# A change to a kernel

A Trainium2 kernel in raw Bass. Each change is traced through the code before it is run; then its result is given, and at the end why.

## The inputs

From the reference program:

~~~python
D_MODEL = 1024
BATCH = 1
SEQ = 512
DEPTH = 1
DEC_BATCH = 8
DEC_SEQ = 4
PAST_LEN = 4096
PAGE_SIZE = 128
EPS = 1e-6
CONV_W = 4
RG_WIDTH = D_MODEL
RG_BLOCKS = 8
RG_BLOCK_W = RG_WIDTH // RG_BLOCKS
RG_C = 8.0
SSD_INNER = 2 * D_MODEL
SSD_HEADDIM = 64
SSD_HEADS = SSD_INNER // SSD_HEADDIM
SSD_GROUPS = 4
SSD_STATE = 128
SSD_GN = SSD_GROUPS * SSD_STATE
SSD_CONV_DIM = SSD_INNER + 2 * SSD_GN
SSD_CHUNK = 128
PEER_HEADS = 8
PEER_NKEYS = 128
PEER_EXPERTS = PEER_NKEYS * PEER_NKEYS
PEER_KEY_DIM = 256
PEER_HALF = PEER_KEY_DIM // 2
PEER_TOPK = 16
PEER_BLOCK = 128
IN_SIZES = (RG_WIDTH, RG_WIDTH, SSD_INNER, SSD_CONV_DIM, SSD_HEADS, 2 * D_MODEL)
IN_WIDTH = sum(IN_SIZES)
IN_SPLITS = [int(v) for v in np.cumsum(IN_SIZES)[:-1]]
kernel_name = 'hawk_ssd_peer_hybrid_step'
~~~

The reference program's inputs, by name, type and shape:

~~~text
x_prompt: float32 [1, 512, 1024]
x_sample: float32 [8, 4, 1024]
state_rg_h: float32 [1, 8, 1024]
state_rg_conv: float32 [1, 8, 3, 1024]
state_ssd_h: float32 [1, 8, 32, 64, 128]
state_ssd_conv: float32 [1, 8, 3, 3072]
norm_mix: float32 [1, 1024]
w_in: float32 [1, 1024, 9248]
rg_conv_w: float32 [1, 4, 1024]
rg_conv_b: float32 [1, 1024]
rg_wa: float32 [1, 8, 128, 128]
rg_ba: float32 [1, 1024]
rg_wx: float32 [1, 8, 128, 128]
rg_bx: float32 [1, 1024]
rg_lam: float32 [1, 1024]
w_rg_out: float32 [1, 1024, 1024]
ssd_conv_w: float32 [1, 4, 3072]
ssd_conv_b: float32 [1, 3072]
ssd_dt_bias: float32 [1, 32]
ssd_a_log: float32 [1, 32]
ssd_d: float32 [1, 32]
ssd_norm: float32 [1, 2048]
w_ssd_out: float32 [1, 2048, 1024]
w_out: float32 [1, 1024, 1024]
norm_ffn: float32 [1, 1024]
peer_wq: float32 [1, 1024, 2048]
peer_keys: float32 [1, 8, 2, 128, 128]
peer_u: float32 [1, 16384, 1024]
peer_v: float32 [1, 16384, 1024]
norm_final: float32 [1024]
~~~

## The kernel

This version passes the check below. Parts that the changes do not touch are left out, as marked.

~~~python
from contextlib import ExitStack
import numpy as np
import concourse.bass as bass
from concourse import mybir
F32 = mybir.dt.float32
F32R = mybir.dt.float32r
U32 = mybir.dt.uint32
ALU = mybir.AluOpType
ACT = mybir.ActivationFunctionType
AX_X = mybir.AxisListType.X
P = 128
D_MODEL = 1024
SEQ = 512
DEC_B, DEC_L = 8, 4
DEC = DEC_B * DEC_L
TOK = SEQ + DEC
HALF = TOK // 2
# ... lines 18 to 20 left out
KT = D_MODEL // P
INNER = 2 * D_MODEL
NH, HD, NG, NST = 32, 64, 4, 128
HPG = NH // NG
XB = INNER // P
CONVB = XB + 2 * NG
RGB = D_MODEL // P
CH = 128
NCH = SEQ // CH
TILES = NCH + 1
# ... lines 31 to 33 left out
ROW = 2 * D_MODEL
# ... lines 35 to 41 left out
SAMP0 = PAD + TOK
SEQW = PAD + DEC_L
CBW = SAMP0 + DEC_B * SEQW
CONVN = CBW - PAD
# ... lines 46 to 49 left out
_PARAMS = [("norm_mix", KT), ("norm_ffn", KT), ("ssd_norm", XB), ("ssd_d", XB), ("conv_w", CONVB * CONV_W),
           ("conv_b", CONVB), ("rg_conv_w", RGB * CONV_W), ("rg_conv_b", RGB), ("rg_ba", RGB), ("rg_bx", RGB),
           ("rg_lam", RGB), ("dt_bias", NH), ("a_log", NH)]
# ... lines 53 to 56 left out
_CONSTS = [("ident", P), ("tri", P), ("mneg", P), ("ones", P), ("tri_s", DEC), ("mneg_s", DEC), ("blk_s", DEC),
           ("bcol", DEC_B), ("sel", DEC), ("iota", TOPK)]
# ... lines 59 to 62 left out
class Chain:
    def __init__(self, eng, sem):
        self.eng, self.sem, self.base, self.k, self.it, self.per = eng, sem, 0, 0, None, 0
# ... lines 66 to 69 left out
    def step(self, ins):
        ins.then_inc(self.sem, 1)
        self.k += 1
    def wait(self):
        self.eng.wait_ge(self.sem, self.value())
# ... lines 75 to 84 left out
def hybrid_layer(nc, a):
    with ExitStack() as ctx:
        def sb(name, shape, dt=F32):
            return ctx.enter_context(nc.sbuf_tensor("s_" + name, shape, dt))
        def sem(name):
            return ctx.enter_context(nc.semaphore(name))
        ps = ctx.enter_context(nc.psum_tensor("ps", [P, 8, 512], F32))
        WORK = 16448
# ... lines 93 to 98 left out
        R1 = region("r1", 2 * KT * TOK)
        R2 = region("r2", CONVB * TOK)
        R3 = region("r3", (RINGW + 2) * KT * P)
        R4 = region("r4", WORK)
# ... lines 103 to 110 left out
        def places(region, start, end, **shapes):
            out, at = {}, start
            for name, shape in shapes.items():
                out[name] = view(region, at, *shape)
                at += int(np.prod(shape))
            assert at <= end, (at, end)
            return out
        X = view(R1, 0, KT, TOK)
        HN = view(R1, KT * TOK, KT, TOK)
        wring = view(R3, 0, RINGW, KT, P)
        whi = view(R3, RINGW * KT * P, 2, KT, P)
        XBC = view(R2, 0, CONVB, TOK)
        M = XBC[:, XB:XB + KT, :]
        R = XBC[:, 0:KT, :]
        wax_all = view(R2, KT * TOK, RGB, 2, P)
        keys = view(R2, 2 * KT * TOK - HS * NKEYS, HS, NKEYS)
        X2T = view(R2, 0, TILES, D_MODEL)
        scs = R2[:, XB * TOK:XB * TOK + HS * NKEYS]
        rows = view(R2, XB * TOK + HS * NKEYS, 2, D_MODEL)
        LOW2 = WORK - KT * TOK
        w = places(R4, 0, LOW2, sq=(KT, TOK), cb=(2, CBW), acc=(2, CBW), rs=(TOK,), gate=(2, TOK),
                   yf=(2, TOK), ssq=(TOK,), t=(2, TOK))
        sq, cb, acc, rs, gate, yf, ssq, tt = w.values()
# ... lines 134 to 139 stand in the diff
        rg_tr, rg_ti, rg_a, rg_q, rg_h, rg_g3 = w.values()
        rg_g, rg_g2 = gate, yf
        w = places(R4, 0, WORK, xdt=(INNER,), xs2=(INNER,), xd=(2, XB * CH), hT=(INNER,), bt=(NG * NST,),
                   cbs=(NG, CH), seg=(2, 512), dec=(2, 512), wgt=(2, 512), eas=(512,), yt=(512,))
        xdt, xs2, xd, hT, bt, cbs, seg, dec, wgt, eas, yt = w.values()
        bm = seg
        w = places(R4, 0, WORK - 2 * TOK, SC=(ITERS + 1, 512), H2T=(TILES, D_MODEL), tb=(D_MODEL,))
        SC, H2T, tb = w.values()
        h2s, qs = tb, x2b
        w = places(R2, TILES * D_MODEL, 2 * KT * TOK - HS * NKEYS, s=(2, NKEYS), s2=(2, NKEYS), c=(TOPK * TOPK,),
# ... lines 150 to 158 left out
        hist = sb("hist", [P, CONVB + RGB, DEC_B, PAD])
        rgh0 = sb("rgh0", [P, RGB, DEC_B])
        hist_p = sb("hist_p", [P, CONVB + RGB, PAD])
        rgho = sb("rgho", [P, RGB, 1 + DEC_B])
        DT, DA = sb("DT", [P, TILES, NH]), sb("DA", [P, TILES, NH])
        half_b, ca, ea_log = sb("half_b", [P, 2 * RGB]), sb("ca", [P, RGB]), sb("ea_log", [P, NH])
        nac, el, ed = sb("nac", [P, NH]), sb("el", [P, NH]), sb("ed", [P, NH])
        c_s = sb("c_s", [P, NG, DEC])
# ... lines 167 to 180 left out
        def pcol(name, i, k=None):
            if k is None:
                return pc(name).unsqueeze(2)[:, i, :]
# ... lines 184 to 187 left out
        ident, tri, ones = cc("ident"), cc("tri"), cc("ones")
        def first_pass(i):
            return isinstance(i, int) and i == 0
        def tokens(k, c):
            return XBC[:, k, c * CH:(c + 1) * CH if c < NCH else TOK]
        def halves(v):
            return v.rearrange("p (h t) -> p h t", h=2)
        def outb(p):
            return ps[:, 2 * p:2 * p + 2, 0:HALF]
        def bc(v, n):
            return v.unsqueeze(2).to_broadcast([v.shape[0], v.shape[1], n])
        def bc1(v, n):
            return v.unsqueeze(1).to_broadcast([v.shape[0], n, v.shape[1]])
        def seqs(v):
            return v[:, SAMP0:CBW].rearrange("p (b l) -> p b l", l=SEQW)
# ... lines 203 to 208 stand in the diff
        out_free = [sem("out_free0"), sem("out_free1")]
        dve_s, act_s, pool_s = sem("dve_steps"), sem("act_steps"), sem("pool_steps")
        sq_ready, stat_ready, root_ready, hn_ready = (sem(n) for n in ("sq_ready", "stat_ready", "root_ready", "hn_ready"))
        dt_mm, sp_in, sp_exp, dt_ready, set_ready = (sem(n) for n in ("dt_mm", "sp_in", "sp_exp", "dt_ready", "set_ready"))
        hist_in, conv_done, state_kept, xbc_ready = (sem(n) for n in ("hist_in", "conv_done", "state_kept", "xbc_ready"))
        samp_ready, small_mm, small_sb, cb_mm, cb_sb = (sem(n) for n in ("samp_ready", "small_mm", "small_sb", "cb_mm", "cb_sb"))
        tr_mm, tr_free_x, tr_free_b, ed_ready, xs2_ready = (
            sem(n) for n in ("tr_mm", "tr_free_x", "tr_free_b", "ed_ready", "xs2_ready"))
        ab_mm, seg_ready, dec_ready, wgt_ready, intra_mm = (
            sem(n) for n in ("ab_mm", "seg_ready", "dec_ready", "wgt_ready", "intra_mm"))
        pair_mm, inter_read, intra_read, inter_mm, eas_ready, y_done, s_mm, h_done, xd_ready = (
            sem(n) for n in ("pair_mm", "inter_read", "intra_read", "inter_mm", "eas_ready", "y_done", "s_mm", "h_done", "xd_ready"))
        h0_in, h0_out = [sem("h0_in0"), sem("h0_in1")], [sem("h0_out0"), sem("h0_out1")]
        h0_dec, bm_ready, hT_out, gb_read = sem("h0_decayed"), sem("bm_ready"), sem("hT_out"), sem("gb_read")
        yg_ready, yf_ready, y_hi, y_gated, yg_sq, ssq_ready, m_ready = (
            sem(n) for n in ("yg_ready", "yf_ready", "y_hi", "y_gated", "yg_squared", "ssq_ready", "m_ready"))
        wax_ready, ax_mm, rg_ri, rg_at, rg_arg, rg_root, rg_scanned, g_in, g_u, g_th, r_ready = (
            sem(n) for n in ("wax_ready", "ax_mm", "rg_ri", "rg_at", "rg_arg", "rg_root", "rg_scanned", "g_in", "g_u", "g_th", "r_ready"))
        x2_ready, x2t_mm, x2t_ready, ss_ready, ss_root = (
            sem(n) for n in ("x2_ready", "x2t_mm", "x2t_ready", "ss_ready", "ss_root"))
        q_ready, sc_mm, sc_ready, sc_moved, h2t_ready, h2s_moved = (
            sem(n) for n in ("q_ready", "sc_mm", "sc_ready", "sc_moved", "h2t_ready", "h2s_moved"))
        fv_ready, ex_ready, idx_ready = sem("fv_ready"), sem("ex_ready"), sem("idx_ready")
        gath = [sem(f"gath{i}") for i in range(RING)]
        gl_in, gl_th, w_ready, diag_ready, slot_free, flushed = (
            sem(n) for n in ("gl_in", "gl_th", "w_ready", "diag_ready", "slot_free", "flushed"))
        fin_mm, fin_ready, stored = sem("fin_mm"), sem("fin_ready"), sem("stored")
# ... lines 236 to 242 stand in the diff
            for j in range(RINGW):
                sp.dma_start(wring[:, j], a["wstream"][j]).then_inc(w_full[j], 16)
            sp.dma_start(hist[:], a["hist"]).then_inc(ld_s, 16)
            sp.dma_start(rgh0[:], a["rgh0"]).then_inc(ld_s, 16)
            def refill(i):
                for j in range(RINGW):
                    sp.wait_ge(unit_done, (i - 1) * RINGW + (j + 1))
                    sp.dma_start(wring[:, j], a["wstream"][i * RINGW + j]).then_inc(w_full[j], 16)
            with sp.Fori(1, U_WO // RINGW + 1) as i:
                refill(i)
            sp.wait_ge(unit_done, U_WO)
            sp.dma_start(X, a["x"]).then_inc(ld_x, 16)
            with sp.Fori(U_WO // RINGW + 1, UNITS // RINGW) as i:
                refill(i)
            sp.wait_ge(state_kept, CONVB + RGB)
            sp.wait_ge(r_ready, RGB)
            sp.dma_start(a["hist_s"], hist[:].rearrange("p n b l -> p n (b l)")).then_inc(stored, 16)
            sp.dma_start(a["hist_p"], hist_p[:]).then_inc(stored, 16)
            sp.dma_start(a["rgho"], rgho[:]).then_inc(stored, 16)
            sp.wait_ge(h2t_ready, 1)
            for q in range(4):
                sp.dma_start(H2T[32 * q:32 * q + DEC, TILES - 1, :], h2s[0:DEC, :]).then_inc(h2s_moved, 16)
            sp.wait_ge(sc_ready, HS)
            for q in range(4):
                sp.dma_start(SC[32 * q:32 * q + DEC, ITERS - 1, :],
                             scs[0:DEC, 512 * q:512 * (q + 1)]).then_inc(sc_moved, 16)
            for i in range(TILES):
                sp.wait_ge(fin_ready, i + 1)
                if i < NCH:
                    sp.dma_start(a["y_prompt"][i * CH:(i + 1) * CH, :], X2T[:, i, :]).then_inc(stored, 16)
                else:
                    sp.dma_start(a["y_sample"], X2T[0:DEC, i, :]).then_inc(stored, 16)
            sp.wait_ge(stored, 16 * (3 + TILES))
        @block.tensor
        def _(pe):
            def unit(u, slot, p, rhs, start=True, stop=True):
                pe.wait_ge(w_lo, u + 1)
                w_high, w_low, (x_high, x_low) = whi[:, slot % 2], wring[:, slot], rhs
                for k in range(KT):
                    for t, (wp, xp) in enumerate(((w_high, x_high), (w_high, x_low), (w_low, x_high))):
                        for h in range(2):
                            last = pe.matmul(ps[:, 2 * p + h, 0:HALF], fr(wp[:, k, :]),
                                             fr(xp[:, k, h * HALF:(h + 1) * HALF]),
                                             start=start and k == 0 and t == 0, stop=stop and k == KT - 1 and t == 2)
                last.then_inc(unit_done, 1)
            def plain_section(u0, o0, n_out, rhs):
                if o0 == 0:
                    for j in range(RINGW):
                        if j >= 2:
                            pe.wait_ge(out_free[j % 2], j // 2)
                        unit(u0 + j, j, j % 2, rhs)
                with pe.Fori(1 if o0 == 0 else 0, n_out // RINGW) as i:
# ... lines 295 to 309 stand in the diff
                n = CH if i < NCH else DEC
                for k in range(KT):
                    for t, (xp, wp) in enumerate(((HN, wdt_hi), (X, wdt_hi), (HN, wdt))):
                        last = pe.matmul(ps[0:n, 6, i * NH:(i + 1) * NH], fr(xp[:, k, i * CH:i * CH + n]),
                                         fr(wp[:, k, :]), start=k == 0 and t == 0, stop=k == KT - 1 and t == 2)
            last.then_inc(dt_mm, 1)
            plain_section(U_XBC, O_XBC, CONVB, hn_parts)
            pe.wait_ge(out_free[0], O_Z // 2)
            pe.wait_ge(out_free[1], O_Z // 2)
            pe.wait_ge(dt_ready, 1)
            pe.wait_ge(root_ready, 1)
# ... lines 321 to 326 left out
            pe.wait_ge(xbc_ready, CONVB)
            def ssd_chunk(c, first):
# ... lines 329 to 334 left out
                pe.matmul(ps[:, 5, NH:2 * NH], ones, dac, start=True, stop=True).then_inc(small_mm, 1)
                for g in range(NG):
                    last = pe.matmul(ps[:, 7, g * CH:(g + 1) * CH], tokens(XB + g, c), tokens(XB + NG + g, c),
                                     start=True, stop=True)
                last.then_inc(cb_mm, 1)
                def acum_rows(hb):
                    if not (first and hb < 2):
                        pe.wait_ge(seg_ready, c * 8 + (hb - 1))
                    for k in range(4):
                        h = 4 * hb + k
                        last = pe.matmul(ps[:, hb % 2, k * CH:(k + 1) * CH], dac[:, h:h + 1].to_broadcast([P, P]),
                                         tri, start=True, stop=True)
                    last.then_inc(ab_mm, 1)
                def transposes(b):
# ... lines 349 to 354 left out
                    for k in range(4):
                        last = pe.transpose(ps[:, 6 if b % 2 == 0 else 3, k * CH:(k + 1) * CH], tokens(4 * b + k, c), ident)
                    last.then_inc(tr_mm, 1)
                def decay_sums(g):
                    if not (first and g == 0):
                        pe.wait_ge(eas_ready, c * NG + g)
                    for k in range(4):
                        last = pair_sums(dac, 4 * g + k, k * CH, CH, tri)
                    last.then_inc(pair_mm, 1)
                def inter(g):
# ... lines 365 to 372 left out
                    for k in range(4):
                        pr = 4 * g + k
                        last = pe.matmul(ps[:, 3, k * CH:(k + 1) * CH], hT[:, pr * P:(pr + 1) * P],
                                         tokens(XB + NG + g, c), start=True, stop=True)
                    last.then_inc(inter_mm, 1)
                def intra(hb):
# ... lines 379 to 381 left out
                    for k in range(4):
                        h = 4 * hb + k
                        o, pr = (h % 2) * HD, (h % HPG) // 2
                        last = pe.matmul(ps[o:o + HD, 2, pr * CH:(pr + 1) * CH], xdt[:, h * HD:(h + 1) * HD],
                                         wgt[:, hb % 2, k * CH:(k + 1) * CH], start=True, stop=True)
# ... lines 387 to 416 left out
            n = DEC
# ... lines 418 to 428 left out
            pe.matmul(ps[:, 5, 2 * NH:(2 + DEC_B) * NH], ones[0:n, :], dam[0:n].rearrange("p b h -> p (b h)"),
# ... lines 430 to 440 left out
            for b in range(5):
                if b >= 2:
                    pe.wait_ge(tr_free_x, NCH * 4 + b - 1)
                for k in range(4):
                    last = pe.transpose(ps[0:n, 6 if b % 2 == 0 else 3, k * P:(k + 1) * P], tokens(4 * b + k, NCH), ident)
# ... lines 446 to 477 left out
                    pe.wait_ge(bm_ready, b + 1)
                    pe.wait_ge(h_done, b + NCH * NG)
                    for g in range(NG):
                        last = pe.matmul(ps[:, 4 + g, :], bm[0:n, j, g * NST:(g + 1) * NST],
                                         xs2[0:n, g * 512:(g + 1) * 512], start=True, stop=True)
                    last.then_inc(s_mm, 1)
            for i in range(DEC_B // RINGW):
                sequences(i)
            pe.wait_ge(h_done, NCH * NG + DEC_B)
            pe.wait_ge(y_done, NCH * NG + 1)
# ... lines 488 to 494 stand in the diff
                    pe.wait_ge(out_free[j], i + O_SO // 2)
                    for kk in range(2):
                        unit(i * RINGW + (U_SO + 2 * j + kk), 2 * j + kk, j,
                             (XBC[:, KT * kk:KT * (kk + 1), :], y_low[kk]), start=kk == 0, stop=kk == 1)
            pe.wait_ge(root_ready, 2)
            def rg_products(i, j, first=False):
                for kk in range(2):
                    pe.wait_ge(out_free[kk], i * 2 + (O_RG // 2 + j))
                    unit(i * RINGW + (U_RG + 2 * j + kk), 2 * j + kk, kk, hn_parts)
                pe.wait_ge(wax_ready, i * 2 + (j + 1))
                pe.wait_ge(conv_done, i * 2 + (CONVB + j + 1))
                if not first:
                    pe.wait_ge(rg_ri, i * 4 + 2 * j)
                for m in range(2):
                    for h in range(2):
                        last = pe.matmul(ps[:, 4 + 2 * m + h, 0:HALF], wax[:, j, m, :],
                                         acc[:, j, h * HALF:(h + 1) * HALF], start=True, stop=True)
# ... lines 512 to 514 left out
            with pe.Fori(1, RGB // 2) as i:
                for j in range(2):
                    rg_products(i, j)
            pe.wait_ge(r_ready, RGB)
            with pe.Fori(0, KT // 2) as i:
                for j in range(2):
                    for kk in range(2):
                        pe.wait_ge(out_free[kk], i * 2 + (O_GA // 2 + j))
                        unit(i * RINGW + (U_GA + 2 * j + kk), 2 * j + kk, kk, hn_parts if kk == 0 else (R, r_low))
            pe.wait_ge(m_ready, 2 * KT)
            pe.wait_ge(rg_ri, 2 * RGB)
# ... lines 526 to 545 stand in the diff
                pe.wait_ge(q_ready, q + 1)
                if not first:
                    pe.wait_ge(sc_ready, q - 1)
                for i in range(NCH):
                    pe.matmul(ps[:, 4 + p, i * CH:(i + 1) * CH], qs[:, p, i * CH:(i + 1) * CH], keys[:, q, :],
                              start=True, stop=True)
                pe.matmul(ps[0:DEC, 6 + p, 0:NKEYS], qs[:, p, SEQ:TOK], keys[:, q, :],
                          start=True, stop=True).then_inc(sc_mm, 1)
            def query(i, j, first=False):
                if not first:
# ... lines 556 to 571 left out
            def experts(it):
# ... lines 573 to 576 left out
                for s in range(SLOTS):
                    pe.wait_ge(diag_ready, it * SLOTS + (s + 1))
                    for h in range(2):
                        last = pe.matmul(ps[:, h, :], diag[:, s % 4, :],
                                         ring[s % RING][:, D_MODEL + 512 * h:D_MODEL + 512 * (h + 1)],
# ... lines 582 to 587 left out
            for h in range(2):
                last = pe.matmul(ps[0:DEC, 2 + h, :], cc("sel"), X2T[:, TILES - 1, 512 * h:512 * (h + 1)],
# ... lines 590 to 592 left out
        def _(act):
            ch = Chain(act, act_s)
            def root(src, dst, scale, done):
                act.activation(dst, src, ACT.Sqrt, bias=epst[:, 0:1], scale=scale).then_inc(done, 1)
            def high(u, slot, fills):
                act.wait_ge(w_full[slot], fills * 16)
                act.activation(fr(whi[:, slot % 2]), wring[:, slot], ACT.Copy).then_inc(w_hi, 1)
            def done_and_next(i, u0, c):
                act.wait_ge(unit_done, i * RINGW + (u0 + c + 1))
                if isinstance(i, int) and i * RINGW + u0 + c + 2 >= UNITS:
                    return
                high(i * RINGW + (u0 + c + 2), (c + 2) % RINGW, i + ((u0 + c + 2) // RINGW + 1))
            def normalised_high(count):
                for k in range(KT):
                    act.wait_ge(xn_ready, count * KT + k + 1)
# ... lines 608 to 615 stand in the diff
            high(0, 0, 1)
            high(1, 1, 1)
            normalised_high(0)
            act.wait_ge(ld_c, 32)
            act.activation(ea_log[:], pc("a_log"), ACT.Exp).then_inc(sp_exp, 1)
            act.wait_ge(sp_in, 1)
            act.activation(sp2, sp3, ACT.Exp).then_inc(sp_exp, 1)
            def to_conv(n, p, banks, frees, first=False):
                if not first:
                    act.wait_ge(conv_done, n - 1)
                    act.wait_ge(state_kept, n - 1)
                ch.step(act.activation(halves(cb[:, p, PAD:PAD + TOK]), outb(banks), ACT.Copy))
                act.activation(seqs(cb[:, p, :])[:, :, PAD:SEQW],
                               ps[:, 2 * banks + 1, SEQ - HALF:HALF].rearrange("p (b l) -> p b l", l=DEC_L),
                               ACT.Copy).then_inc(out_free[frees], 1)
            def silu_out(n, p):
                act.wait_ge(conv_done, n + 1)
                act.activation(XBC[:, n, :], acc[:, p, 0:TOK], ACT.Silu).then_inc(xbc_ready, 1)
# ... lines 634 to 641 left out
            with act.Fori(1, CONVB // RINGW) as i:
                for c in range(RINGW):
                    xbc_block(i, c)
            silu_out(CONVB - 1, 1)
            act.wait_ge(state_kept, CONVB)
            def ssd_chunk(c, first):
# ... lines 648 to 650 left out
                act.activation(cbs, ps[:, 7, :].rearrange("p (g t) -> p g t", t=CH), ACT.Copy).then_inc(cb_sb, 1)
# ... lines 652 to 657 left out
                def decays(hb):
# ... lines 659 to 661 left out
                    for k in range(4):
                        last = act.activation(dec[:, hb % 2, k * CH:(k + 1) * CH], seg[:, hb % 2, k * CH:(k + 1) * CH],
# ... lines 664 to 669 left out
                act.activation(bt, ps[:, 6, :], ACT.Copy).then_inc(tr_free_b, 1)
# ... lines 671 to 682 left out
            n = DEC
            act.wait_ge(cb_mm, NCH + 1)
            act.wait_ge(wgt_ready, NCH * 8)
            act.activation(cbs[0:n, 0, 0:NG * n], ps[0:n, 7, 0:NG * n], ACT.Copy).then_inc(cb_sb, 1)
# ... lines 687 to 695 left out
            act.activation(bt[0:n, :], ps[0:n, 6, :], ACT.Copy).then_inc(tr_free_b, 1)
# ... lines 697 to 699 left out
            for b in range(DEC_B):
                j = b % 2
                done_and_next(b // RINGW, U_GB, b % RINGW)
                act.activation(halves(M[:, b, :]), outb(0), ACT.Tanh, scale=0.5).then_inc(gb_read, 1)
# ... lines 704 to 710 left out
            def z_gate(i, c):
# ... lines 712 to 714 left out
                act.activation(halves(gate[:, c % 2, :]), outb(c % 2), ACT.Silu).then_inc(out_free[c % 2], 1)
            def gated_parts(i, c):
# ... lines 717 to 720 left out
                act.activation(acc[:, j, 0:TOK], tt[:, j, :], ACT.Square).then_inc(yg_sq, 1)
                act.wait_ge(yf_ready, i * RINGW + (c + 1))
                act.activation(fr(XBC[:, i * RINGW + c, :]), yf[:, j, :], ACT.Copy).then_inc(y_hi, 1)
# ... lines 724 to 732 left out
            act.wait_ge(stat_ready, 2)
            root(ps[:, 4:6, 0:HALF], halves(rs), 1.0 / INNER, root_ready)
# ... lines 735 to 740 left out
            def rg_block(i, j, first=False):
                b = i * 2 + j
                done_and_next(i, U_RG, 2 * j)
                to_conv(b + CONVB, j, 0, 0)
# ... lines 745 to 747 left out
                act.activation(halves(rg_g[:, j, :]), outb(1), ACT.Copy).then_inc(out_free[1], 1)
                act.wait_ge(out_free[1], b + (O_RG // 2 + 1))
                act.activation(rg_g2[:, j, :], rg_g[:, j, :], ACT.Square).then_inc(g_in, 1)
# ... lines 751 to 753 left out
                act.activation(halves(rg_tr), ps[:, 4:6, 0:HALF], ACT.Tanh, scale=0.5,
                               bias=half_b[:].unsqueeze(2)[:, b, :]).then_inc(rg_ri, 1)
                act.activation(halves(rg_ti), ps[:, 6:8, 0:HALF], ACT.Tanh, scale=0.5,
                               bias=half_b[:, RGB:2 * RGB].unsqueeze(2)[:, b, :]).then_inc(rg_ri, 1)
                cab = ca[:].unsqueeze(2)[:, b, :]
# ... lines 759 to 765 left out
            act.wait_ge(y_gated, XB)
            rg_block(0, 0, True)
            rg_block(0, 1)
            with act.Fori(1, RGB // 2) as i:
                for j in range(2):
                    rg_block(i, j)
            act.wait_ge(r_ready, RGB)
            with act.Fori(0, KT // 2) as i:
                for j in range(2):
                    done_and_next(i, U_GA, 2 * j)
# ... lines 776 to 796 stand in the diff
                    m = CH if i < NCH else DEC
                    if base and i == NCH:
                        act.wait_ge(flushed, ITERS + 1)
                    act.activation(tb[0:m, :], X2T[0:m, i, :], ACT.Square, accum_out=fss[0:m, i:i + 1]).then_inc(ss_ready, 1)
                    act.wait_ge(ss_ready, base + i + 1)
                root(fss[:, 0:TILES], fss[:, TILES:2 * TILES], 1.0 / D_MODEL, ss_root)
            act.wait_ge(x2t_ready, 2 * KT)
            token_norms(0)
            SCv = SC[:, 0:NCH * 4, :].rearrange("p (t r) (k n) -> p t (r k) n", r=4, n=NKEYS)
            scsv = scs.rearrange("p (q n) -> p q n", n=NKEYS)
            def keep_query(i, c):
# ... lines 808 to 810 left out
                act.activation(halves(qs[:, c % 2, :]), outb(c % 2), ACT.Copy).then_inc(q_ready, 1)
            def keep_scores(q, p):
                act.wait_ge(sc_mm, q + 1)
                for i in range(NCH):
                    ch.step(act.activation(SC[:, i * 4:(i + 1) * 4, :].rearrange("p r (k n) -> p (r k) n", n=NKEYS)[:, q, :],
                                           ps[:, 4 + p, i * NKEYS:(i + 1) * NKEYS], ACT.Copy))
                act.activation(scsv[0:DEC, q, :], ps[0:DEC, 6 + p, 0:NKEYS], ACT.Copy).then_inc(sc_ready, 1)
# ... lines 818 to 834 left out
            def groups(it, j):
                for q in range(TOPK // GROUP):
# ... lines 837 to 840 left out
                    for s in range(GROUP):
# ... lines 842 to 844 left out
                        act.activation(diag[:, sl % 4, :], ident, ACT.Copy,
# ... lines 846 to 853 left out
                softmax_exp(it * 2 + 2)
                groups(it, 1)
            act.wait_ge(flushed, ITERS)
            token_norms(TILES)
        @block.gpsimd
        def _(pool):
            ch = Chain(pool, pool_s)
            ch.step(pool.memset(fss[:], 0.0))
            ch.step(pool.memset(cb[:, :, 0:PAD], 0.0))
            pool.memset(epst[:], EPS).then_inc(set_ready, 1)
# ... lines 864 to 876 stand in the diff
                    pool.wait_ge(conv_done, n - 1)
                pool.tensor_copy(seqs(cb[:, p, :])[:, :, 0:PAD], hist[:, n, :, :]).then_inc(hist_in, 1)
                pool.wait_ge(out_free[frees], freed)
                pool.wait_ge(hist_in, n + 1)
                ch.step(pool.tensor_copy(hist_p[:, n, :], cb[:, p, SEQ:PAD + SEQ]))
                pool.tensor_copy(hist[:, n, :, :], seqs(cb[:, p, :])[:, :, DEC_L:SEQW]).then_inc(state_kept, 1)
            def xbc_side(i, c):
                low(i * RINGW + (U_XBC + c + 2), (c + 2) % RINGW)
                conv_side(i * RINGW + c, c % 2, c % 2, i * 2 + (c // 2 + 1), first_pass(i) and c < 2)
            for c in range(RINGW):
                xbc_side(0, c)
            with pool.Fori(1, CONVB // RINGW) as i:
# ... lines 889 to 891 left out
                ch.leave(CONVB // RINGW - 1)
            pool.wait_ge(xbc_ready, CONVB)
            pool.wait_ge(state_kept, CONVB)
            pool.wait_ge(dt_ready, 1)
            pool.memset(hT, 0.0).then_inc(set_ready, 1)
            def skips(c, n):
                if c >= 2:
                    pool.wait_ge(y_done, (c - 1) * NG)
                pool.tensor_tensor(xd[:, c % 2, 0:XB * n].rearrange("p (k t) -> p k t", t=n), XBC[:, 0:XB, c * CH:c * CH + n],
# ... lines 901 to 908 left out
            n = DEC
            skips(0, CH)
            for c in range(NCH):
                state_inputs(c, CH)
                skips(c + 1, CH if c + 1 < NCH else n)
            ch.step(pool.tensor_copy(c_s[:], XBC[:, XB + NG:CONVB, SEQ:TOK]))
# ... lines 915 to 918 left out
            def sequence(i, c, first=False):
# ... lines 920 to 922 left out
                pool.tensor_tensor(bm[0:n, j, :], bt[0:n, :], cc("bcol", n).unsqueeze(2)[:, b, :].to_broadcast([n, NG * NST]),
# ... lines 924 to 932 left out
            def y_lows(half, i):
                for c in range(RINGW):
# ... lines 935 to 937 left out
                    pool.tensor_tensor(fr(y_low[half][:, i * RINGW + c, :]), yf[:, c % 2, :], fr(XBC[:, n, :]),
                                       ALU.subtract).then_inc(y_gated, 1)
# ... lines 940 to 949 left out
            def rg_side(i, j, first=False):
# ... lines 951 to 955 left out
                conv_side(b + CONVB, j, 0, b + (O_RG // 2 + 1))
                low(i * RINGW + (U_RG + 2 * j + 3), (2 * j + 3) % RINGW)
            rg_side(0, 0, True)
            rg_side(0, 1, True)
            with pool.Fori(1, RGB // 2) as i:
                ch.enter(i - 1, 2)
                for j in range(2):
                    rg_side(i, j)
                ch.leave(RGB // 2 - 1)
            lows(U_GA, U_WO)
# ... lines 966 to 972 stand in the diff
            low(UNITS - 1, RINGW - 1)
            def gathers(it, j):
                pool.wait_ge(idx_ready, it * 2 + (j + 1))
                for s in range(TOPK):
                    sl = j * TOPK + s
                    if isinstance(it, int) and sl == 2:
                        pool.wait_ge(unit_done, UNITS)
                    if not (isinstance(it, int) and sl < RING):
                        pool.wait_ge(slot_free, it * SLOTS + (sl - RING + 1))
                        pool.nop(nofuse=True)
# ... lines 983 to 989 left out
            with pool.Fori(1, ITERS) as it:
                gathers(it, 0)
                gathers(it, 1)
        @block.vector
        def _(dve):
            ch = Chain(dve, dve_s)
            def normalise(count):
                gain = "norm_mix" if count == 1 else "norm_ffn"
                dve.wait_ge(root_ready, 1 if count == 1 else 3)
                ch.link(dve.reciprocal(rs, rs))
# ... lines 1000 to 1005 stand in the diff
            ch.link(dve.tensor_copy(fr(wdt_hi), wdt))
            ch.step(dve.tensor_tensor(fr(wdt), wdt, fr(wdt_hi), ALU.subtract))
            normalise(1)
            dve.wait_ge(dt_mm, 1)
            ch.wait()
            nt = NCH * NH
            ch.step(dve.tensor_tensor(sp1[:, 0:nt].rearrange("p (t h) -> p t h", h=NH),
                                      ps[:, 6, 0:nt].rearrange("p (t h) -> p t h", h=NH), bc1(pc("dt_bias"), NCH), ALU.add))
            ch.step(dve.tensor_tensor(sp1[0:DEC, nt:nt + NH], ps[0:DEC, 6, nt:nt + NH], pc("dt_bias")[0:DEC, :], ALU.add))
            ch.link(dve.tensor_scalar(sp1[:, nt + NH:168], pc("rg_lam"), -1.0, None, ALU.mult))
# ... lines 1016 to 1034 left out
            ch.step(dve.tensor_scalar(half_b[:, 0:RGB], pc("rg_ba"), 0.5, None, ALU.mult))
            dve.tensor_scalar(half_b[:, RGB:2 * RGB], pc("rg_bx"), 0.5, None, ALU.mult).then_inc(dt_ready, 1)
            def conv(n, p, frees, freed, weights, bias, blk, guard):
# ... lines 1038 to 1042 left out
                ch.link(dve.tensor_scalar(o, row[:, PAD:CBW], pcol(weights, blk, PAD), pcol(bias, blk), ALU.mult, ALU.add))
# ... lines 1044 to 1046 left out
                dve.tensor_copy(acc[:, p, SEQ:TOK].rearrange("p (b l) -> p b l", l=DEC_L),
# ... lines 1048 to 1050 left out
            with dve.Fori(1, CONVB // 2) as i:
# ... lines 1052 to 1055 left out
                ch.leave(CONVB // 2 - 1)
            def ssd_chunk(c, first):
# ... lines 1058 to 1063 left out
                def segments(hb):
# ... lines 1065 to 1067 left out
                    dve.tensor_tensor(seg[:, hb % 2, :].rearrange("p (k t) -> p k t", t=CH),
                                      ps[:, hb % 2, :].rearrange("p (k t) -> p k t", t=CH), bc1(cc("mneg"), 4),
                                      ALU.add).then_inc(seg_ready, 1)
                def weights(hb):
# ... lines 1072 to 1076 left out
                    dve.tensor_tensor(wgt[:, hb % 2, :].rearrange("p (k t) -> p k t", t=CH),
                                      dec[:, hb % 2, :].rearrange("p (k t) -> p k t", t=CH), bc1(cbs[:, hb // 2, :], 4),
# ... lines 1079 to 1093 left out
                for g in range(NG):
# ... lines 1095 to 1110 left out
                    dve.tensor_tensor(XBC[:, 4 * g:4 * g + 4, c * CH:(c + 1) * CH],
                                      yt.rearrange("p (k t) -> p k t", t=CH), xd[:, c % 2, 512 * g:512 * (g + 1)].rearrange("p (k t) -> p k t", t=CH),
# ... lines 1113 to 1118 left out
            dve.wait_ge(state_kept, CONVB)
            dve.wait_ge(xbc_ready, CONVB)
# ... lines 1121 to 1123 left out
            n = DEC
# ... lines 1125 to 1167 left out
            dve.tensor_tensor(XBC[:, 0:XB, SEQ:TOK], yt.rearrange("p (k t) -> p k t", t=n), xd[:, NCH % 2, 0:XB * n].rearrange("p (k t) -> p k t", t=n),
# ... lines 1169 to 1171 left out
            ch.link(dve.memset(ssq, 0.0))
# ... lines 1173 to 1181 left out
            def square_sum(b, j):
                dve.wait_ge(yg_sq, b + 1)
                dve.tensor_tensor(ssq, ssq, acc[:, j, 0:TOK], ALU.add).then_inc(ssq_ready, 1)
# ... lines 1185 to 1193 left out
            dve.wait_ge(root_ready, 2)
            ch.link(dve.reciprocal(rs, rs))
            dve.wait_ge(gb_read, KT)
            with dve.Fori(0, KT // 2) as i:
                for j in range(2):
                    b = i * 2 + j
                    dve.wait_ge(unit_done, i * 4 + (U_SO + 2 * j + 2))
                    dve.scalar_tensor_tensor(out=halves(M[:, b, :]), in0=halves(M[:, b, :]), scalar=1.0, in1=outb(j),
                                             op0=ALU.add, op1=ALU.mult).then_inc(out_free[j], 1)
                    dve.wait_ge(out_free[j], i + (O_SO // 2 + 1))
                    dve.tensor_tensor(M[:, b, :], M[:, b, :], rs, ALU.mult).then_inc(m_ready, 1)
            def rg_conv(b, j, guard):
                conv(b + CONVB, j, 0, b + (O_RG // 2 + 1), "rg_conv_w", "rg_conv_b", b, guard)
# ... lines 1207 to 1214 left out
            def rg_states(b, j):
                dve.wait_ge(conv_done, b + (CONVB + 1))
                ch.link(dve.scalar_tensor_tensor(out=tt[:, 1, :], in0=rg_ti, scalar=1.0, in1=acc[:, j, 0:TOK],
# ... lines 1218 to 1220 left out
                a0 = rg_a[:, SEQ:TOK].rearrange("p (b l) -> p b l", l=DEC_L)[:, :, 0]
                b0 = tt[:, 1, SEQ:TOK].rearrange("p (b l) -> p b l", l=DEC_L)[:, :, 0]
# ... lines 1223 to 1227 left out
                ch.step(dve.tensor_copy(rgho[:, b, 0:1], rg_h[:, SEQ - 1:SEQ]))
                ch.step(dve.tensor_copy(rgho[:, b, 1:1 + DEC_B],
                                        rg_h[:, SEQ:TOK].rearrange("p (b l) -> p b l", l=DEC_L)[:, :, DEC_L - 1]))
# ... lines 1231 to 1233 left out
                ch.link(dve.tensor_scalar(fr(R[:, b, :]), tt[:, 0, :], 1.0, None, ALU.mult))
                dve.tensor_tensor(fr(r_low[:, b, :]), tt[:, 0, :], fr(R[:, b, :]), ALU.subtract).then_inc(r_ready, 1)
# ... lines 1236 to 1243 left out
            with dve.Fori(1, RGB // 2 - 1) as i:
# ... lines 1245 to 1247 left out
                ch.leave(RGB // 2 - 2)
            rg_block(RGB - 2, 0, (ax_mm, RGB - 2))
            rg_arguments(RGB - 1, 1)
            rg_states(RGB - 1, 1)
            dve.wait_ge(r_ready, RGB)
            with dve.Fori(0, KT) as b:
                ch.enter(b, 2)
                dve.wait_ge(out_free[0], b + (O_GA // 2 + 1))
                dve.wait_ge(unit_done, b * 2 + (U_GA + 2))
                dve.scalar_tensor_tensor(out=halves(tt[:, 0, :]), in0=halves(gate[:, 0, :]), scalar=1.0, in1=outb(1),
                                         op0=ALU.add, op1=ALU.mult).then_inc(out_free[1], 1)
                dve.wait_ge(out_free[1], b + (O_GA // 2 + 1))
                ch.link(dve.scalar_tensor_tensor(out=tt[:, 1, :], in0=tt[:, 0, :], scalar=0.5, in1=M[:, b, :],
                                                 op0=ALU.mult, op1=ALU.add))
                ch.link(dve.tensor_scalar(fr(M[:, b, :]), tt[:, 1, :], 1.0, None, ALU.mult))
# ... lines 1263 to 1274 stand in the diff
            normalise(2)
            dve.wait_ge(ss_root, 1)
            dve.wait_ge(ld_rows, 16)
            ch.link(dve.reciprocal(fss[:, TILES:2 * TILES], fss[:, TILES:2 * TILES]))
            for i in range(TILES):
                m = CH if i < NCH else DEC
                last = dve.scalar_tensor_tensor(out=H2T[:, i, :] if i < NCH else h2s[0:m, :], in0=X2T[0:m, i, :],
                                                scalar=fss[0:m, TILES + i:TILES + i + 1], in1=rows[0:m, 0, :],
                                                op0=ALU.mult, op1=ALU.mult)
                if i < NCH:
                    ch.step(last)
# ... lines 1286 to 1289 left out
            def top16(vals, idxs, src, src2):
                apart()
                ch.link(dve.max(vals[:, 0:8], src))
                apart()
                ch.step(dve.max_index(idxs[:, 0:8], vals[:, 0:8], src))
                ch.link(dve.match_replace(src2, vals[:, 0:8], src, LOWEST))
# ... lines 1296 to 1324 left out
            def slots(it, j):
                for q in range(TOPK // GROUP):
                    gi = it * (SLOTS // GROUP) + (j * (TOPK // GROUP) + q + 1)
                    for s in range(GROUP):
# ... lines 1329 to 1331 left out
                        u = ring[sl % RING][:, 0:D_MODEL]
# ... lines 1333 to 1344 left out
            def flush(it, tile):
                dve.wait_ge(slot_free, it * SLOTS + SLOTS if isinstance(it, int) else it * SLOTS)
                y = X2T[:, tile, :].rearrange("p (h d) -> p h d", h=2)
# ... lines 1348 to 1371 left out
            dve.tensor_copy(X2T[0:DEC, NCH, :].rearrange("p (h d) -> p h d", h=2), ps[0:DEC, 2:4, :]).then_inc(flushed, 1)
            dve.wait_ge(ss_root, 2)
            ch.link(dve.reciprocal(fss[:, TILES:2 * TILES], fss[:, TILES:2 * TILES]))
            for i in range(TILES):
                m = CH if i < NCH else DEC
                dve.scalar_tensor_tensor(out=X2T[0:m, i, :], in0=X2T[0:m, i, :], scalar=fss[0:m, TILES + i:TILES + i + 1],
# ... lines 1378 to 1385 left out
def _constants():
# ... lines 1387 to 1390 left out
    i, s = np.arange(P), np.arange(DEC)
    same = s[:, None] // DEC_L == s[None, :] // DEC_L
    put("ident", np.eye(P))
    put("tri", i[:, None] <= i[None, :])
    put("mneg", np.where(i[:, None] <= i[None, :], 0.0, NEG))
    put("ones", np.ones((P, P)))
# ... lines 1397 to 1400 left out
    put("sel", i[:, None] % DEC == s[None, :])
    put("iota", np.broadcast_to(np.arange(TOPK), (P, TOPK)))
    return c
def kernel(**inputs):
# ... lines 1405 to 1407 left out
    x = np.concatenate([g["x_prompt"][0], g["x_sample"].reshape(DEC, D_MODEL)], 0)
    w_in = g["w_in"][0]
    cuts = np.cumsum([0, RGB * P, RGB * P, INNER, CONVB * P, NH, D_MODEL, D_MODEL])
# ... lines 1411 to 1416 left out
    arrays = {
# ... lines 1418 to 1426 left out
        "rows": np.broadcast_to(np.stack([g["norm_ffn"][0], g["norm_final"]]), (P, 2, D_MODEL)),
# ... lines 1428 to 1438 left out
    outs = {"y_prompt": (SEQ, D_MODEL), "y_sample": (DEC, D_MODEL), "hist_s": (P, CONVB + RGB, DEC_B * PAD),
            "hist_p": (P, CONVB + RGB, PAD),
            "rgho": (P, RGB, 1 + DEC_B), "prompt_h": (P, INNER), "sample_h_out": (DEC_B, P, INNER)}
# ... lines 1442 to 1454 left out
    ssd_c, rg_c = hists[:, :CONVB * P], hists[:, CONVB * P:]
    return (
        o["y_prompt"][None], o["y_sample"].reshape(DEC_B, DEC_L, D_MODEL),
# ... lines 1458 to 1462 left out
~~~

## The check

Each version is built for the chip and then run in the instruction-level simulator with its race detector on. The run must end, and the outputs must be finite and agree with the reference within bounds. A version can fail by a data race, a semaphore race, a deadlock, NaN or inf, wrong values, a read of memory that it has not written, or a refusal by the build. The simulator fills memory that was never written with NaN and refuses most reads of bytes that still belong to an earlier tile.

## Change 1, to the kernel above

~~~diff
--- before.py
+++ after.py
@@ -134,6 +134,8 @@
         w = places(R4, LOW2, WORK, sp1=(168,), sp2=(168,), sp3=(168,), sp4=(168,))
         sp1, sp2, sp3, sp4 = w.values()
         x2b = view(R4, WORK - 2 * TOK, 2, TOK)
+        w = places(R4, KT * TOK, LOW2, a=(KT // 2, TOK), other=(4 * CBW - KT // 2 * TOK + TOK,), b=(KT // 2, TOK))
+        sq2 = [w["a" if b < KT // 2 else "b"][:, b % (KT // 2), :] for b in range(KT)]
         y_low = [sq, view(R4, LOW2, KT, TOK)]
         m_low, r_low = y_low
         w = places(R4, 0, KT * TOK, tr=(TOK,), ti=(TOK,), a=(TOK,), q=(TOK,), h=(TOK,), g3=(TOK,))
@@ -203,6 +205,7 @@
         def fr(v):
             return bass.AP(tensor=rounded[v.tensor.name], offset=v.offset, ap=v.ap)
         ld_x, ld_c, ld_s, ld_late, ld_rows = sem("ld_x"), sem("ld_consts"), sem("ld_small"), sem("ld_late"), sem("ld_rows")
+        ld_xp = [sem(f"ld_x_part{i}") for i in range(4)]
         w_full = [sem(f"w_full{i}") for i in range(RINGW)]
         w_hi, w_lo, unit_done = sem("w_hi"), sem("w_lo"), sem("unit_done")
         xn_ready, hn_hi = sem("xn_ready"), sem("hn_hi")
@@ -236,7 +239,8 @@
         block = ctx.enter_context(nc.Block())
         @block.sync
         def _(sp):
-            sp.dma_start(X, a["x"]).then_inc(ld_x, 16)
+            for i in range(4):
+                sp.dma_start(X[:, 2 * i:2 * i + 2, :], a["x"][:, 2 * i:2 * i + 2, :]).then_inc(ld_xp[i], 16)
             sp.dma_start(con[:], a["consts"]).then_inc(ld_c, 16)
             sp.dma_start(par[:], a["params"]).then_inc(ld_c, 16)
             sp.dma_start(wdt, a["wdt"]).then_inc(ld_s, 16)
@@ -295,15 +299,16 @@
                     for j in range(RINGW):
                         pe.wait_ge(out_free[j % 2], i * 2 + (o0 + j) // 2)
                         unit(i * RINGW + (u0 + j), j, j % 2, rhs)
-            def stats(src, n):
-                for k in range(n):
-                    for h in range(2):
-                        last = pe.matmul(ps[:, 4 + h, 0:HALF], ones, src[:, k, h * HALF:(h + 1) * HALF],
-                                         start=k == 0, stop=k == n - 1)
-                last.then_inc(stat_ready, 1)
+            def stats(src, k, n, bank, col):
+                for h in range(2):
+                    last = pe.matmul(ps[:, bank + h, col:col + HALF], ones, src[:, h * HALF:(h + 1) * HALF],
+                                     start=k == 0, stop=k == n - 1)
+                if k == n - 1:
+                    last.then_inc(stat_ready, 1)
             pe.wait_ge(ld_c, 32)
-            pe.wait_ge(sq_ready, 1)
-            stats(sq, KT)
+            for k in range(KT):
+                pe.wait_ge(sq_ready, k // 2 + 1)
+                stats(sq[:, k, :], k, KT, 4, 0)
             pe.wait_ge(hn_ready, KT)
             hn_parts = (HN, X)
             for i in range(TILES):
@@ -488,7 +493,7 @@
             pe.wait_ge(gb_read, KT)
             plain_section(U_Z, O_Z, XB, hn_parts)
             pe.wait_ge(ssq_ready, XB)
-            stats(ssq.unsqueeze(1), 1)
+            stats(ssq, 0, 1, 4, 0)
             pe.wait_ge(y_gated, XB)
             with pe.Fori(0, KT // 2) as i:
                 for j in range(2):
@@ -526,20 +531,24 @@
             def turn(b):
                 p = b % 2
                 pe.wait_ge(x2_ready, b + 1)
-                if b >= 2:
-                    pe.wait_ge(x2t_ready, 2 * b - 2)
+                if b >= 1:
+                    pe.wait_ge(x2t_ready, 2 * b)
                 for i in range(NCH):
-                    pe.transpose(ps[:, 4 + p, i * CH:(i + 1) * CH], x2b[:, p, i * CH:(i + 1) * CH], ident)
-                pe.transpose(ps[0:DEC, 6 + p, 0:P], x2b[:, p, SEQ:TOK], ident).then_inc(x2t_mm, 1)
+                    pe.transpose(ps[:, 4, i * CH:(i + 1) * CH], x2b[:, p, i * CH:(i + 1) * CH], ident)
+                pe.transpose(ps[0:DEC, 5, 0:P], x2b[:, p, SEQ:TOK], ident).then_inc(x2t_mm, 1)
+            def row_squares(b):
+                pe.wait_ge(sq_ready, 4 + b + 1)
+                stats(sq2[b], b, KT, 6, 0)
             for b in range(KT):
                 pe.wait_ge(out_free[b % 2], (O_WO + b) // 2)
                 unit(U_WO + b, b % RINGW, b % 2, (M, m_low))
                 if b >= 1:
                     turn(b - 1)
+                if b >= 2:
+                    row_squares(b - 2)
             turn(KT - 1)
-            pe.wait_ge(sq_ready, 2)
-            pe.wait_ge(x2t_ready, 2 * KT)
-            stats(sq, KT)
+            row_squares(KT - 2)
+            row_squares(KT - 1)
             pe.wait_ge(hn_ready, 2 * KT)
             pe.wait_ge(ld_late, 32)
             def scores(q, p, first=False):
@@ -608,8 +617,9 @@
                     act.activation(fr(HN[:, k, :]), X[:, k, :], ACT.Copy).then_inc(hn_hi, 1)
             for j in range(2):
                 act.dma_start(h0[:, j, :], a["sample_h_in"][j]).then_inc(h0_in[j], 16)
-            act.wait_ge(ld_x, 16)
-            act.activation(sq, X, ACT.Square).then_inc(sq_ready, 1)
+            for i in range(4):
+                act.wait_ge(ld_xp[i], 16)
+                act.activation(sq[:, 2 * i:2 * i + 2, :], X[:, 2 * i:2 * i + 2, :], ACT.Square).then_inc(sq_ready, 1)
             act.wait_ge(set_ready, 1)
             act.wait_ge(stat_ready, 1)
             root(ps[:, 4:6, 0:HALF], halves(rs), 1.0 / D_MODEL, root_ready)
@@ -776,21 +786,22 @@
                     act.wait_ge(m_ready, i * 2 + (j + KT))
                     act.activation(halves(gate[:, 0, :]), outb(0), ACT.Tanh, scale=0.5).then_inc(out_free[0], 1)
                     done_and_next(i, U_GA, 2 * j + 1)
+            act.wait_ge(state_kept, CONVB + RGB)
             act.wait_ge(set_ready, 3)
             for b in range(KT):
                 p = b % 2
                 done_and_next(0, U_WO, b) if b < RINGW else done_and_next(1, U_WO, b - RINGW)
                 act.wait_ge(x2_ready, b + 1)
                 act.activation(X[:, b, :], x2b[:, p, :], ACT.Copy).then_inc(out_free[p], 1)
+                act.activation(sq2[b], x2b[:, p, :], ACT.Square).then_inc(sq_ready, 1)
                 act.wait_ge(x2t_mm, b + 1)
-                act.activation(X2T[:, 0:NCH, b * P:(b + 1) * P], ps[:, 4 + p, :].rearrange("p (t d) -> p t d", d=P),
+                act.activation(X2T[:, 0:NCH, b * P:(b + 1) * P], ps[:, 4, :].rearrange("p (t d) -> p t d", d=P),
                                ACT.Copy).then_inc(x2t_ready, 1)
-                act.activation(X2T[0:DEC, NCH, b * P:(b + 1) * P], ps[0:DEC, 6 + p, 0:P], ACT.Copy).then_inc(x2t_ready, 1)
+                act.activation(X2T[0:DEC, NCH, b * P:(b + 1) * P], ps[0:DEC, 5, 0:P], ACT.Copy).then_inc(x2t_ready, 1)
             act.dma_start(rows, a["rows"]).then_inc(ld_rows, 16)
             act.wait_ge(out_free[1], O_WQ // 2)
-            act.activation(sq, X, ACT.Square).then_inc(sq_ready, 1)
             act.wait_ge(stat_ready, 3)
-            root(ps[:, 4:6, 0:HALF], halves(rs), 1.0 / D_MODEL, root_ready)
+            root(ps[:, 6:8, 0:HALF], halves(rs), 1.0 / D_MODEL, root_ready)
             normalised_high(1)
             def token_norms(base):
                 for i in range(TILES):
@@ -864,13 +875,8 @@
             def low(u, slot):
                 pool.wait_ge(w_hi, u + 1)
                 pool.tensor_tensor(fr(wring[:, slot]), wring[:, slot], fr(whi[:, slot % 2]), ALU.subtract).then_inc(w_lo, 1)
-            def normalised_low(count):
-                for k in range(KT):
-                    pool.wait_ge(hn_hi, count * KT + k + 1)
-                    pool.tensor_tensor(fr(X[:, k, :]), X[:, k, :], fr(HN[:, k, :]), ALU.subtract).then_inc(hn_ready, 1)
             low(0, 0)
             low(1, 1)
-            normalised_low(0)
             pool.wait_ge(ld_s, 16 * 3)
             def conv_side(n, p, frees, freed, first=False):
                 if not first:
@@ -966,7 +972,6 @@
             pool.wait_ge(unit_done, U_WO)
             pool.memset(X2T[:, NCH, :], 0.0).then_inc(set_ready, 1)
             lows(U_WO, U_WQ)
-            normalised_low(1)
             pool.memset(SC[:, ITERS, :], 0.0).then_inc(set_ready, 1)
             lows(U_WQ, UNITS - RINGW)
             low(UNITS - 2, RINGW - 2)
@@ -1000,6 +1005,9 @@
                 for k in range(KT):
                     dve.scalar_tensor_tensor(out=X[:, k, :], in0=X[:, k, :], scalar=pcol(gain, k), in1=rs,
                                              op0=ALU.mult, op1=ALU.mult).then_inc(xn_ready, 1)
+                for k in range(KT):
+                    dve.wait_ge(hn_hi, (count - 1) * KT + k + 1)
+                    dve.tensor_tensor(fr(X[:, k, :]), X[:, k, :], fr(HN[:, k, :]), ALU.subtract).then_inc(hn_ready, 1)
             ch.step(dve.memset(sp1, 0.0))
             dve.wait_ge(ld_c, 32)
             dve.wait_ge(ld_s, 16 * 3)
@@ -1263,12 +1271,13 @@
                 dve.tensor_tensor(fr(m_low[:, b, :]), tt[:, 1, :], fr(M[:, b, :]), ALU.subtract).then_inc(m_ready, 1)
                 dve.wait_ge(m_ready, b + (KT + 1))
                 ch.leave(KT)
-            dve.wait_ge(ld_x, 32)
+            dve.wait_ge(ld_x, 16)
             for b in range(KT):
                 p = b % 2
                 dve.wait_ge(unit_done, U_WO + b + 1)
                 if b >= 2:
                     dve.wait_ge(out_free[p], (O_WO + b) // 2)
+                    dve.wait_ge(sq_ready, 4 + b - 1)
                     dve.wait_ge(x2t_mm, b - 1)
                 dve.scalar_tensor_tensor(out=halves(x2b[:, p, :]), in0=outb(p), scalar=0.5, in1=halves(X[:, b, :]),
                                          op0=ALU.mult, op1=ALU.add).then_inc(x2_ready, 1)
~~~

### Trace

1. The hunks in order.
 - Views: `sq2` is laid over R4 words `KT * TOK` to `LOW2`, in pieces `a`, `other`, `b`.
 - Semaphores: four `ld_xp`.
 - sync: X is loaded in four parts of two k-rows, counted on `ld_xp`.
 - tensor: `stats` takes one k and a bank; the first statistics wait `sq_ready` 1 to 4; the SSQ call is reshaped.
 - tensor, WO: `turn` uses only banks 4 and 5; `row_squares` accumulates in banks 6 and 7 from `sq2`.
 - scalar: squares in four parts; a wait on `state_kept`; per-b squares into `sq2`; the last root reads banks 6 and 7.
 - gpsimd: `normalised_low` is removed, both calls.
 - vector: the low subtraction moves into `normalise`; `ld_x` 32 becomes 16; a wait on `sq_ready` is added.

2. Sizes. `pcol(weights, blk, PAD)` picks the last of 4 taps, so PAD = 3. TOK = 544, HALF = 272, SAMP0 = 547, CBW = 547 + 56 = 603. In R4 words: sq 0–4352, cb 4352–5558, acc 5558–6764, rs 6764–7308, gate 7308–8396, yf 8396–9484, ssq 9484–10028, tt 10028–11116; LOW2 = 12096. `sq2` piece a is 4352–6528, other is 2412 − 2176 + 544 = 780 words to 7308, and b is 7308–9484. So `sq2[0..3]` lies on cb and acc, `sq2[4..7]` on gate and yf; rs and m_low (0–4352) are avoided, and the assertion on the end holds.

3. Are X parts used before they land? Scalar waits `ld_xp[i]` at 16 for rows 2i and 2i+1, then `sq_ready` reaches i+1; tensor waits `k // 2 + 1`, so k = 0 needs 1, k = 3 needs 2, k = 7 needs 4. Vector reads X only after `root_ready` 1, which follows `stat_ready` 1 and so all four parts. One semaphore per part keeps the counts unmixed, as the Trainium skill's DMA page asks of transfers in flight. The reload of X is now the only increment of `ld_x`, which makes 16 the right value.

4. Does the moved low subtraction deadlock or read early? Vector issues eight `xn_ready` increments, then waits `hn_hi` at `(count - 1) * KT + k + 1`: 1 to 8 for count 1, 9 to 16 for count 2. Scalar's `normalised_high(0)` waits `xn_ready` 1 to 8, which vector has already issued. Each `hn_hi` follows the matching X write and the read of it, so `X[:, k, :]` is safe to overwrite. `hn_ready` still gets 8 per pass.

5. PSUM in WO. `turn(b)` writes bank 4 and 32 partitions of bank 5, after `x2t_ready` 2b, both copies of b − 1. `row_squares` starts at b = 0 in banks 6 and 7, stops at b = 7, and no other group starts in those banks meanwhile, so the bits that the Trainium skill's PSUM page says a first matmul clears belong to this sum only. The earlier gate readers of 6:8 are covered by `pe.wait_ge(rg_ri, 2 * RGB)`. Root 3 reads `ps[:, 6:8, 0:HALF]` after `stat_ready` 3, and scores in 6 + p wait for `hn_ready` 16. No conflict here.

6. Wait cycle in WO? Scalar at b waits `x2t_mm` b+1; for b < 7 `turn(b)` follows unit U_WO+b+1, whose high part was issued by scalar before b. Vector at b = 2 waits `sq_ready` 5, that is `sq2[0]` written; at b = 7 it waits 10, `sq2[5]`, scalar's last read of slot 1 before that. Tensor at b = 2 runs `row_squares(0)`, waiting 5; the final one waits 12. All are reachable.

7. Do old users of the `sq2` bytes remain? cb is read by the pool history copies, closed by `act.wait_ge(state_kept, CONVB + RGB)`. gate[:, 0] is last read by the vector GA loop, whose own `out_free[1]` wait precedes every `x2_ready`. acc and yf end with the RG section, before `r_ready` RGB. Closed for older users.

8. Do newer users arrive too early? `places(R4, 0, ..., SC=(ITERS + 1, 512), H2T=(TILES, D_MODEL), tb=(D_MODEL,))` starts at word 0. ITERS is on a line left out, yet bounded: the end is 16448 − 1088 = 15360, less 5120 and 1024, so ITERS + 1 is at most 18; SC rows 0–15 hold the prompt and row ITERS − 1 the samples, so ITERS is at least 17. Hence ITERS = 17, and `SC[:, ITERS, :]` is words 8704–9216. `sq2[6]` is 7308 + 1088 = 8396–8940 and `sq2[7]` is 8940–9484. The row overlaps both.

9. When does `pool.memset(SC[:, ITERS, :], 0.0)` run? Before the diff, `normalised_low(1)` stood directly before it and waited `hn_hi` up to 16, hence after root 3 and all statistics. That block is deleted. What remains in front is `lows(U_WO, U_WQ)`. Its body is left out; `low(UNITS - 2, ...)` and `low(UNITS - 1, ...)` closing the sequence show it running two units ahead, to U_WQ + 1. `low(u)` waits only `w_hi` u + 1. With U_WQ = U_WO + 8, the last is given by scalar's `done_and_next` at b = 7, `high(U_WO + 9)`.

10. By scalar's queue at b = 7: `done_and_next`, which raises that `w_hi`; then the wait on `x2_ready` 8, the X copy, then `act.activation(sq2[7], ...)`. So the pool may run its subtraction and memset while scalar writes `sq2[7]`, and while tensor's `row_squares(6)` and `row_squares(7)` read words 8704–9216. Does anything hold the pool back? `low` waits for nothing besides `w_hi`. Does anything hold the readers until after the memset? `row_squares` waits only `sq_ready` 11 and 12, from scalar; scalar there waits `x2_ready` and `x2t_mm`; vector waits `unit_done`, `out_free`, `sq_ready`, `x2t_mm`; the `set_ready` 3 wait is met earlier by the X2T memset. Unit U_WQ + 1, which needs this `w_lo`, comes after both reads. Neither direction is ordered.

11. Forecast: the loading, PSUM and wait counts hold. The first fault expected is the pool's clearing of SC row 17 over `sq2[6]` and `sq2[7]`, unordered with scalar's write and tensor's reads since the removed `hn_hi` waits. It is unordered on every schedule, so the race detector should report it; wrong sums of squares would be a secondary effect if zeros landed between write and read.

Verdict before the run: it fails with a data race (chance of passing: 5 in 100).

### Result

The version failed with a data race.

~~~text
RaceCondition: Single-core race (core 0)
WRITE(s_r4) without proper synchronization with prior op READ(s_r4) which is PE instruction #6067, but this WRITE is only synchronized with PE instructions through #6058.
Prior Instruction I-3845 :  PE Matmult out=[dt.float32@ps_set+3584:[[4096, 128], [1, 272]]] in=[dt.float32@s_r4_set+8668:[[16448, 128], [1, 272]], dt.float32@s_con_set+384:[[664, 128], [1, 128]]] start_tensor_calc=False stop_tensor_calc=False tile_size=(128, 128) tile_position=(0, 0) 
Current Instruction I-6900 :  PL Memset out=[dt.float32@s_r4_set+8704:[[16448, 128], [1, 512]]] mode=Const constant=0  update:S[set_ready]++1
~~~

## Trying a fix

Steps 8 to 10 found it. I-6900 clears `s_r4` words 8704–9216, SC row 17. I-3845, PE #6067, reads from 8668, the second half of `sq2[6]`, in `row_squares(6)`. Pool is ordered only through PE #6058. The repair must hold the memset until the last `row_squares` read.

~~~diff
--- before.py
+++ after.py
@@ -973,4 +973,5 @@
             pool.memset(X2T[:, NCH, :], 0.0).then_inc(set_ready, 1)
             lows(U_WO, U_WQ)
+            pool.wait_ge(stat_ready, 3)
             pool.memset(SC[:, ITERS, :], 0.0).then_inc(set_ready, 1)
             lows(U_WQ, UNITS - RINGW)
~~~

The third `stat_ready` increment sits on the last matmul of `row_squares(7)`, so it follows every tensor read of `sq2` and, through `sq_ready` 12, scalar's writes. No cycle is expected: WO needs only lows likely issued before the wait, and the WQ units follow the statistics. The remaining risk is a later fault that this stop hid, in the scores or experts, where the removed pool waits might have ordered something unprinted. Chance of passing: 88 in 100.

The patched version passed the check.

The run confirms that ordering the clear after the last statistics matmul removes the reported race and builds no deadlock; the patched version was not run on a chip. The patch cures the fault. It holds back only the clear: if `lows` runs two units ahead, as step 9 takes it, the pool's `lows(U_WQ, UNITS - RINGW)` behind it starts with a `w_hi` count that scalar raises only after its own wait for `stat_ready` 3. All parts of the change stay. No second place to mend shows in the printed lines.

## Why change 1 failed

Engines are ordered only by semaphores, so clearing bytes that another engine has used must be ordered, directly or through other engines, after their last use. Before the change `sq2` did not exist, and the statistics read `sq`; the waits of `normalised_low(1)`, on `hn_hi` up to 16, put the clear after all of them. The wait on `stat_ready` 3 suffices in their place because matmuls complete in program order, by the Trainium skill's TensorE page. A chip would be exposed as well (not run): zeros could enter the sums, or squares could remain in the SC row.

The trace in hindsight. The forecast was right, and steps 8 to 10 decided it. The message bears out ITERS = 17, since 17 × 512 = 8704, and the place of `sq2[6]`, since 8396 + 272 = 8668. Step 9 rested on the left-out body of `lows` and on U_WQ = U_WO + 8. The order that the message grants the pool fits it: #6058 is likely the last transpose of `turn(6)`, and scalar waits for `x2t_mm` 7 before its `done_and_next` at b = 7. The message shows only the tensor read; step 10's other pair, scalar's write of `sq2[7]`, follows from the code and was not reported. The try's forecast of no cycle rested on the body of `lows` too.

To carry over. When a change deletes a block from one engine's queue, list the waits in the deleted block and ask which later reads and writes on that queue relied on them. When it also places a buffer on other bytes, compare the words of those later accesses with the new buffer's, and look for another chain of waits that orders them.
